# A change to a kernel

A Trainium2 kernel in raw Bass. Each change is traced through the code before it is run; then its result is given, and at the end why.

## The inputs

From the reference program:

~~~python
D_MODEL = 1024
BATCH = 1
SEQ = 512
DEPTH = 1
CHUNK = 64
Q_BLOCK = 128
N_HEADS = 8
QK_NOPE_DIM = 64
QK_ROPE_DIM = 32
V_HEAD_DIM = 64
Q_LORA_RANK = 512
KV_LORA_RANK = 256
MLA_WIDTH = N_HEADS * V_HEAD_DIM
ROPE_THETA = 10000.0
POOL_WINDOWS = (2, 4, 8, 16)
N_POOL_GROUPS = len(POOL_WINDOWS)
POOL_WIDTH = D_MODEL // 2
POOL_GROUP_DIM = POOL_WIDTH // N_POOL_GROUPS
MIX_WIDTH = MLA_WIDTH + POOL_WIDTH
IN_COLS = Q_LORA_RANK + KV_LORA_RANK + QK_ROPE_DIM + POOL_WIDTH
D_FF = 2816
LN_EPS = 1e-5
RMS_EPS = 1e-6
N_SUBLAYERS = 3
ALPHA = (2.0 * DEPTH) ** 0.25
BETA = (8.0 * DEPTH) ** -0.25
kernel_name = "hybrid_mla_multiscale_pool_macaron_deepnorm_adaln"
_drawn_inputs = setup_inputs
def setup_inputs(seed: int = 0) -> dict:
    key = jax.random.key(seed)
    ks = jax.random.split(key, 24)
    f32 = jnp.float32
    def nrm(k, shape, scale):
        return jax.random.normal(k, shape, f32) * scale
    x = jax.random.normal(ks[0], (BATCH, SEQ, D_MODEL), f32)
    c = jax.random.normal(ks[1], (BATCH, D_MODEL), f32)
    offsets = jax.random.randint(ks[2], (BATCH, 1), 0, 1024, dtype=jnp.int32)
    positions = offsets + jnp.arange(SEQ, dtype=jnp.int32)[None, :]
    return {
        'x': x,
        'c': c,
        'positions': positions,
        'ln_in_g': 1.0 + nrm(ks[3], (D_MODEL,), 0.02),
        'ln_in_b': nrm(ks[4], (D_MODEL,), 0.02),
        'w_ada': nrm(ks[5], (DEPTH, D_MODEL, N_SUBLAYERS * 3 * D_MODEL), 0.5 * D_MODEL ** -0.5),
        'b_ada': nrm(ks[6], (DEPTH, N_SUBLAYERS * 3 * D_MODEL), 0.02),
        'ffn1_w_in': nrm(ks[7], (DEPTH, D_MODEL, 2 * D_FF), D_MODEL ** -0.5),
        'ffn1_w_out': nrm(ks[8], (DEPTH, D_FF, D_MODEL), BETA * D_FF ** -0.5),
        'w_in': nrm(ks[9], (DEPTH, D_MODEL, IN_COLS), D_MODEL ** -0.5),
        'q_norm_g': 1.0 + nrm(ks[10], (DEPTH, Q_LORA_RANK), 0.02),
        'kv_norm_g': 1.0 + nrm(ks[11], (DEPTH, KV_LORA_RANK), 0.02),
        'w_uq': nrm(ks[12], (DEPTH, Q_LORA_RANK, N_HEADS * (QK_NOPE_DIM + QK_ROPE_DIM)), Q_LORA_RANK ** -0.5),
        'w_ukv': nrm(ks[13], (DEPTH, KV_LORA_RANK, N_HEADS * (QK_NOPE_DIM + V_HEAD_DIM)), KV_LORA_RANK ** -0.5),
        'pool_w': nrm(ks[14], (DEPTH, N_POOL_GROUPS, POOL_GROUP_DIM, POOL_GROUP_DIM), POOL_GROUP_DIM ** -0.5),
        'pool_b': nrm(ks[15], (DEPTH, N_POOL_GROUPS, POOL_GROUP_DIM), 0.02),
        'pool_scale': 1.0 + nrm(ks[16], (DEPTH, POOL_WIDTH), 0.02),
        'w_out': nrm(ks[17], (DEPTH, MIX_WIDTH, D_MODEL), BETA * MIX_WIDTH ** -0.5),
        'ffn2_w_in': nrm(ks[18], (DEPTH, D_MODEL, 2 * D_FF), D_MODEL ** -0.5),
        'ffn2_w_out': nrm(ks[19], (DEPTH, D_FF, D_MODEL), BETA * D_FF ** -0.5),
        'post_ln_g': 1.0 + nrm(ks[20], (DEPTH, N_SUBLAYERS, D_MODEL), 0.02),
        'post_ln_b': nrm(ks[21], (DEPTH, N_SUBLAYERS, D_MODEL), 0.02),
    }
def setup_inputs(seed=0):
    import zlib
    import numpy as np
    out = dict(_drawn_inputs(seed))
    spreads = {}
    factors = {'ln_in_g': 3.003,
     'ln_in_b': 2.864,
     'b_ada': 5.94,
     'q_norm_g': 8.0,
     'kv_norm_g': 8.0,
     'w_uq': 5.049,
     'pool_b': 8.0,
     'pool_scale': 8.0}
    for name, (base, spread) in spreads.items():
        noise = np.random.default_rng([zlib.crc32(name.encode()), seed]).standard_normal(out[name].shape)
        drawn = base * np.exp(spread * noise) if base else spread * noise
        out[name] = __import__('jax').numpy.asarray(drawn.astype(out[name].dtype))
    for name, factor in factors.items():
        out[name] = (out[name] * factor).astype(out[name].dtype)
    return out
~~~

## The kernel

This version passes the check below. Parts that the changes do not touch are left out, as marked.

~~~python
import math
from contextlib import ExitStack
import numpy as np
import concourse.bass as bass
from concourse import mybir
P = 128
TOK = 512
D = 1024
KD = D // P
D_FF = 2816
FT = D_FF // P
HEADS, NOPE, ROPE, VDIM = 8, 64, 32, 64
QR, KVR = 512, 256
KQ, KKV = QR // P, KVR // P
WINDOWS = (2, 4, 8, 16)
NPG = len(WINDOWS)
PADW = 16
CHUNK = 64
# ... lines 19 to 24 stand in the diff
LEAD = 3
# ... lines 26 to 31 stand in the diff
DOWN = DPM * KD
N_PROJ = 2 + 1 + KQ + NPG
MIX = N_PROJ + 1 + 1 + HEADS // 2 + KD
F1 = 0
F1_DOWN = F1 + UP
MX = F1_DOWN + DOWN
U_KNOPE = MX + N_PROJ
U_V = U_KNOPE + 1
U_UQ = U_V + 1
# ... lines 41 to 45 left out
C_LNG = 0
C_LNB = C_LNG + 4 * KD
C_BADA = C_LNB + 4 * KD
C_QG = C_BADA + 9 * KD
# ... lines 50 to 53 left out
C_SIGN = C_FREQ + 1
C_RCNT = C_SIGN + 1
C_ID = C_RCNT + PADW
COLS = C_ID + P
ADA = 9 * KD
# ... lines 59 to 92 left out
def split_next(base, i):
    if base != F1:
        return base + i + LEAD
    if i < SLOTS:
        return EARLY + i
    return i + LEAD if i + LEAD >= EARLY + SLOTS else None
def up_bank(f, t):
    if f == 0:
        return 2 * t if t < EARLY // 2 else 2 * ((t - EARLY // 2) % 2)
# ... lines 102 to 107 left out
def build(nc, xT, wunits, ada_w, c_rows, pos_rows, cols_dram, pool_w, outT):
    F32, F32R, BF16, I32 = (mybir.dt.float32, mybir.dt.float32r, mybir.dt.bfloat16, mybir.dt.int32)
    ALU, ACT, AX = mybir.AluOpType, mybir.ActivationFunctionType, mybir.AxisListType
    ADD, SUB, MUL = ALU.add, ALU.subtract, ALU.mult
    with ExitStack() as ctx:
        def sb(name, shape, dt=F32, where=ctx):
            return where.enter_context(nc.sbuf_tensor(name, shape, dt))
        def sem(name):
            return ctx.enter_context(nc.semaphore(name))
        cols = sb("cols", [P, COLS])
        mod = sb("mod", [P, ADA])
        modb = sb("modb", [P, ADA])
# ... lines 120 to 123 left out
        h_hi = sb("h_hi", [P, KD, TOK], F32R)
        h_lo = sb("h_lo", [P, KD, TOK], F32R)
        x = sb("x", [P, KD, TOK])
# ... lines 127 to 129 left out
        act_t = sb("act_t", [P, 2, TOK])
        s_sum = sb("s_sum", [P, TOK])
        q_sum = sb("q_sum", [P, TOK])
        sq = sb("sq", [P, 2, TOK])
        var = sb("var", [P, TOK])
        y0 = sb("y0", [P, TOK])
        tmp = sb("tmp", [P, TOK])
        rstd = sb("rstd", [P, TOK])
        shift = sb("shift", [P, TOK])
        scale1 = sb("scale1", [P, 3, KD])
        G = sb("G", [P, 3, KD])
# ... lines 141 to 148 stand in the diff
        ident = cols[:, C_ID:C_ID + P]
        def parts(n, lo, hi):
            if SLOTS <= n < EARLY:
                return w_hi_early[:, n - SLOTS, lo:hi], w_lo_early[:, n - SLOTS, lo:hi]
            return w_hi[:, w_slot(n), lo:hi], w_lo[:, w_slot(n), lo:hi]
        with ExitStack() as start:
            ada_first = sb("ada_first", [P, FIRST_RING, D], F32, start)
# ... lines 156 to 162 stand in the diff
            trstd = sb("trstd", [P, QB], F32, start)
            tshift = sb("tshift", [P, QB], F32, start)
        ffn_ctx = ExitStack()
        a_hi1 = sb("a_hi1", [P, FT, TOK], F32R, ffn_ctx)
        a_lo1 = sb("a_lo1", [P, FT, TOK], F32R, ffn_ctx)
        c_act = sb("c_act", [P, D], F32, ffn_ctx)
# ... lines 169 to 171 left out
        cqn_hi = sb("cqn_hi", [P, KQ, TOK], F32R, mix_ctx)
        cqn_lo = sb("cqn_lo", [P, KQ, TOK], F32R, mix_ctx)
        ckvn_hi = sb("ckvn_hi", [P, KKV, TOK], F32R, mix_ctx)
        ckvn_lo = sb("ckvn_lo", [P, KKV, TOK], F32R, mix_ctx)
        ckv = sb("ckv", [P, KKV, TOK], F32, mix_ctx)
        cq = sb("cq", [P, KQ, TOK], F32, mix_ctx)
        u = sb("u", [P, NPG, PADW + TOK], F32, mix_ctx)
        wsum = sb("wsum", [P, 2, PADW + TOK], F32, mix_ctx)
        Q = sb("Q", [P, HEADS, TOK], F32, mix_ctx)
        K = sb("K", [P, HEADS, TOK], F32, mix_ctx)
        V = sb("V", [P, QB, HEADS * VDIM], F32, mix_ctx)
        pt_even = sb("pt_even", [P, QB, TOK], F32, mix_ctx)
        poolw = sb("poolw", [P, NPG * P], F32, mix_ctx)
        nmax = sb("nmax", [P, HEADS * QB], F32, mix_ctx)
        psums = sb("psums", [P, HEADS * QB], F32, mix_ctx)
        pinv = sb("pinv", [P, HEADS * QB], F32, mix_ctx)
        mix_ctx.close()
        ffn_ctx = ExitStack()
        a_hi2 = sb("a_hi2", [P, FT, TOK], F32R, ffn_ctx)
        a_lo2 = sb("a_lo2", [P, FT, TOK], F32R, ffn_ctx)
        ffn_ctx.close()
        prob = cq
        PT = [pt_even[:, :, :], u[:, :, PADW:PADW + TOK]]
        kr = V[:, 1, :]
        rope_t = tmp
        pos_i = V[:, 0, :].bitcast(I32)
# ... lines 198 to 203 stand in the diff
        s_ada1 = [sem(f"ada_first_loaded{i}") for i in range(FIRST_RING)]
        s_raw = [sem(f"raw_loaded{i}") for i in range(SLOTS)]
        s_ada = [sem(f"ada_loaded{i}") for i in range(2)]
        s_adadone = sem("ada_tiles_done")
        s_cact = sem("c_act_ready")
        s_ones, s_pad = sem("ones_ready"), sem("pad_ready")
        s_hi, s_lo = sem("w_hi_done"), sem("w_lo_done")
        s_used = sem("units_used")
# ... lines 212 to 221 stand in the diff
        s_cc = [sem(f"shift_copied{p}") for p in range(4)]
        s_xs = [sem(f"x_shifted{p}") for p in range(4)]
        s_acc = [sem(f"sums_done{p}") for p in range(4)]
        s_st = [sem(f"stats_done{p}") for p in range(4)]
        s_rq = [sem(f"root_act{p}") for p in range(4)]
        s_rv = [sem(f"root_dve{p}") for p in range(4)]
        s_nx = [sem(f"normal_steps{p}") for p in range(4)]
        s_hf = [sem(f"h_full{p}") for p in range(4)]
        s_hh = [sem(f"h_hi_done{p}") for p in range(4)]
        s_hl = [sem(f"h_lo_done{p}") for p in range(4)]
# ... lines 232 to 256 left out
        T_Q = T_V + QB
        T_PL = T_Q + HEADS
        T_END = T_PL + NPG
        BY = (["a"] * 2 + ["d"] + ["a"] * KQ + ["d"] * NPG + ["ad"] * (HEADS // 2) + ["a"] * QB
# ... lines 261 to 277 left out
        def res_done(p):
            return (s_res[p], KD) if p else (s_tfree, KD)
        def attn_steps():
            n = HEADS * QB
            for k in range(n + 6):
                yield (k, k if k < n else None, k - 1 if 0 <= k - 1 < n else None,
                       k - 3 if 0 <= k - 3 < n else None,
                       (k - 4) // QB if (k - 4) % QB == QB - 1 and 0 <= k - 4 < n else None,
                       (k - 5) // QB if (k - 5) % QB == QB - 1 and 0 <= k - 5 < n else None)
        @block.sync
        def _(sp):
            sp.dma_start(cols[:], cols_dram).then_inc(s_cols, 16)
# ... lines 290 to 293 left out
            sp.dma_start(c_act[:], c_rows).then_inc(s_c, 16)
            def unit(n):
                slot, width = n % SLOTS, unit_width(n)
                if n >= SLOTS:
                    sp.wait_ge(s_lo, n - SLOTS + 1)
                sp.dma_start(raw[:, slot, 0:width], wunits[n][:, 0:width]).then_inc(s_raw[slot], 16)
            def ada(a):
                if a >= 2:
# ... lines 302 to 315 stand in the diff
                unit(n)
            for i in range(RING_TILES - 2):
                if split_next(F1, i) is not None:
                    unit(split_next(F1, i) + SLOTS)
                ada(i + 2)
            for n in range(split_next(F1, RING_TILES - 3) + SLOTS + 1, MX + SLOTS + LEAD):
                unit(n)
            sp.wait_ge(s_adadone, ADA)
# ... lines 324 to 326 left out
            for n in range(MX + SLOTS + LEAD, UNITS):
                unit(n)
            for m in range(KD):
                sp.wait_ge(s_hh[3], m + 1)
# ... lines 331 to 333 left out
        def _(pe):
            mm = nc.tensor.matmul
            def mm3(out, lhs, rhs, first, last):
                (lh, ll), (rh, rl) = lhs, rhs
                mm(out, lh, rh, start=first, stop=False)
                mm(out, lh, rl, start=False, stop=False)
                return mm(out, ll, rh, start=False, stop=last)
            def w(n, col):
                return parts(n, col, col + P)
            def h(k):
                return h_hi[:, k, :], h_lo[:, k, :]
            def first_units(base, p):
                for j in range(3):
                    pe.wait_ge(s_lo, base + j + 1)
                for k in range(KD):
                    pe.wait_ge(s_hh[p], k + 1)
                    for j in range(3):
                        wh, wl = w(base + j, k * P)
                        mm(bank[j][:], wh, h_hi[:, k, :], start=k == 0, stop=False)
                        mm(bank[j][:], wl, h_hi[:, k, :], start=False, stop=False)
                    pe.wait_ge(s_hl[p], k + 1)
                    for j in range(3):
                        wh, _ = w(base + j, k * P)
                        last = mm(bank[j][:], wh, h_lo[:, k, :], start=False, stop=k == KD - 1)
                        if k == KD - 1:
                            last.then_inc(s_used, 1)
            def whole_unit(n, out):
                for k in range(KD):
                    last = mm3(out, w(n, k * P), h(k), k == 0, k == KD - 1)
                last.then_inc(s_used, 1)
            def up(base, f, t, halves=range(2)):
                for j in halves:
                    n = base + 2 * t + j
                    pe.wait_ge(s_lo, n + 1)
                    if j == 0 and t >= 2:
                        pe.wait_ge(s_prod[f], t - 2 if f == 0 and t < EARLY // 2 + 2 else t - 1)
                    whole_unit(n, bank[up_bank(f, t) + j][:])
            def transpose_x(k):
                if k >= 2:
                    pe.wait_ge(s_tfree, k - 1)
                for t in range(QB):
                    last = nc.tensor.transpose(bank[6 + k % 2][:, t * P:(t + 1) * P],
                                               x_tok[:, t, k * P:(k + 1) * P], ident)
                last.then_inc(s_tp, 1)
            def early_units():
                pe.wait_ge(s_cols, 16)
                for k in range(KD):
# ... lines 381 to 395 stand in the diff
                            mm3(bank[k][:], w(k, kk * P), h(kk), kk == 0, False)
                    pe.wait_ge(s_hh[0], k + 1)
                    for j in range(min(k + 1, EARLY)):
# ... lines 399 to 412 stand in the diff
                mm(bank[MEAN][:], ones_t[:], x[:, 0, :], start=True, stop=True).then_inc(s_cm[p], 1)
            def stats_begin(p):
                pe.wait_ge(s_acc[p], 2 * (KD - 2))
                mm(bank[MEAN][:], ones_d[:], s_sum[:], start=True, stop=False)
                mm(bank[SQR][:], ones_d[:], q_sum[:], start=True, stop=False)
            def stats_end(p):
                pe.wait_ge(s_e[p], KD)
                mm(bank[MEAN][:], ones_d[:], x[:, KD - 1, :], start=False, stop=True).then_inc(s_st[p], 1)
                pe.wait_ge(s_sq[p], KD)
                mm(bank[SQR][:], ones_d[:], sq[:, (KD - 1) % 2, :], start=False, stop=True)\
                    .then_inc(s_st[p], 1)
            def down_tile(base, per, p, rhs, k_last, m, ready):
                y = bank[Y0 + m % 2][:]
                for j in range(per):
# ... lines 427 to 430 left out
                    for kk in range(k_last if j == per - 1 else KD):
# ... lines 432 to 438 left out
                        last = mm3(y, w(n, kk * P), rhs(k), k == 0,
                                   j == per - 1 and kk == k_last - 1)
                    last.then_inc(s_used, 1)
# ... lines 442 to 445 left out
            def ffn(base, f, p, a_hi, a_lo):
                if f == 0:
                    early_units()
                    for t in range(EARLY // 2, FT):
# ... lines 450 to 463 left out
            for t in range(3, N_PROJ):
# ... lines 465 to 468 left out
                if t == 4:
                    pe.wait_ge(s_msum, 1)
                    mm(bank[MEAN][:], ones_t[:], s_sum[:], start=True, stop=True).then_inc(s_mst, 1)
                if t == 7:
                    pe.wait_ge(s_msum, KQ)
                    mm(bank[SQR][:], ones_t[:], q_sum[:], start=True, stop=True).then_inc(s_mst, 1)
            pe.wait_ge(s_lo, U_KNOPE + 1)
            pe.wait_ge(s_ll, KKV)
            for j in range(HEADS // 2):
                t = T_KN + j
                emptied(pe, t - 4)
                for k in range(KKV):
                    last = mm3(bank[t % 4][:], w(U_KNOPE, (k * 4 + j) * P),
                               (ckvn_hi[:, k, :], ckvn_lo[:, k, :]), k == 0, k == KKV - 1)
                last.then_inc(s_used if j == HEADS // 2 - 1 else s_grp, 1)
            pe.wait_ge(s_lo, U_V + 1)
            for j in range(QB):
                t = T_V + j
                emptied(pe, t - 4)
                for k in range(KKV):
                    c0 = k * HEADS * VDIM
                    last = mm3(bank[t % 4][:],
# ... lines 491 to 493 left out
                last.then_inc(s_used if j == QB - 1 else s_grp, 1)
            for hd in range(HEADS):
# ... lines 496 to 499 left out
                for k in range(KQ):
                    last = mm3(bank[t % 4][:], w(U_UQ + hd // 2, (hd % 2 * KQ + k) * P),
                               (cqn_hi[:, k, :], cqn_lo[:, k, :]), k == 0, k == KQ - 1)
                last.then_inc(s_used if hd % 2 else s_grp, 1)
# ... lines 504 to 512 left out
            for step, k, _, kt, hv, _ in attn_steps():
# ... lines 514 to 520 left out
                if kt is not None:
# ... lines 522 to 528 left out
                    for j in range(i + 1):
                        last = nc.tensor.transpose(out[:, j * P:(j + 1) * P],
                                                   prob[:, kt % 3, j * P:(j + 1) * P], ident)
                    last.then_inc(s_t, 1)
                if hv is not None:
                    pe.wait_ge(s_te, QB * (hv + 1))
# ... lines 535 to 537 left out
                    for j in range(QB):
                        last = mm(bank[hv // 2 % 2][r0:r0 + VDIM, j * P:],
                                  V[:, j, hv * VDIM:(hv + 1) * VDIM], PT[hv % 2][:, j, j * P:],
                                  start=j == 0, stop=j == QB - 1)
                    last.then_inc(s_pv, 1)
# ... lines 543 to 545 left out
        def act_hi(act, n):
            slot, width = n % SLOTS, unit_width(n)
            act.wait_ge(s_raw[slot], 16 * (n // SLOTS + 1))
            if n >= EARLY:
                act.wait_ge(s_used, w_before(n))
            nc.scalar.activation(parts(n, 0, width)[0], raw[:, slot, 0:width], ACT.Copy)\
                .then_inc(s_hi, 1)
        def dve_lo(dve, n):
# ... lines 554 to 556 left out
            nc.vector.tensor_tensor(lo, raw[:, slot, 0:width], hi.bitcast(F32), SUB).then_inc(s_lo, 1)
        @block.scalar
        def _(act):
            fn = nc.scalar.activation
            def root(p, mean_at):
                act.wait_ge(s_st[p], mean_at)
                fn(tmp[:], bank[MEAN][:], ACT.Square).then_inc(s_rq[p], 1)
                act.wait_ge(s_rv[p], 1)
                fn(y0[:], var[:], ACT.Ln).then_inc(s_rq[p], 1)
                act.wait_ge(s_rq[p], 2)
                fn(y0[:], y0[:], ACT.Exp, scale=-0.5).then_inc(s_rq[p], 1)
            def preload(n, func):
                act.wait_ge(s_ones, 3)
                fn(unused[:, n:n + 1], halfpi[:], func)
            def h_split(p):
                for m in range(KD):
                    act.wait_ge(s_hf[p], m + 1)
                    fn(h_hi[:, m, :], act_t[:, m % 2, :], ACT.Copy).then_inc(s_hh[p], 1)
            def square(p, m):
                if m == 0:
                    return
                if m == 1:
                    act.wait_ge(s_xs[p], 1)
                    fn(q_sum[:], x[:, 0, :], ACT.Square).then_inc(s_sq[p], 1)
# ... lines 581 to 583 left out
                fn(sq[:, m % 2, :], x[:, m, :], ACT.Square).then_inc(s_sq[p], 1)
            def up(base, f, a_hi):
                for t in range(FT + 1):
                    if t < FT and split_next(base, 2 * t) is not None:
                        act_hi(act, split_next(base, 2 * t))
                    if t >= 1:
                        act.wait_ge(s_prod[f], t)
                        fn(a_hi[:, t - 1, :], act_t[:, (t - 1) % 2, :], ACT.Copy).then_inc(s_ah[f], 1)
                    if t < FT:
# ... lines 593 to 595 left out
                        fn(act_t[:, t % 2, :], bank[up_bank(f, t)][:], ACT.Silu).then_inc(s_silu[f], 1)
                        if split_next(base, 2 * t + 1) is not None:
                            act_hi(act, split_next(base, 2 * t + 1))
            def ffn(base, f, p, a_hi):
                up(base, f, a_hi)
                for m in range(KD):
                    for j in range(DPM):
                        n = base + UP + DPM * m + j + LEAD
                        if j == DPM - 1 and m < KD - 1:
                            square(p, m)
                        if n < UNITS:
                            act_hi(act, n)
                preload(2 + f, ACT.Ln)
                square(p, KD - 1)
# ... lines 610 to 636 stand in the diff
                act.wait_ge(s_used, MX + t + 1)
                fn(dst, bank[t % 4][:], ACT.Copy)
                fn(sq_dst, bank[t % 4][:], ACT.Square).then_inc(s_eva, 1)
                act_hi(act, MX + t + LEAD)
            def rms_root(which):
                act.wait_ge(s_mv, 4 * which + 1)
                fn(y0[:], var[:], ACT.Ln).then_inc(s_ma, 1)
                act.wait_ge(s_ma, 2 * which + 1)
                fn(y0[:], y0[:], ACT.Exp, scale=-0.5).then_inc(s_ma, 1)
            latent(0, ckv[:, 0, :], s_sum[:])
            latent(1, ckv[:, 1, :], sq[:, 0, :])
            act_hi(act, MX + 2 + LEAD)
# ... lines 649 to 653 left out
            for j in range(KKV):
                act.wait_ge(s_full, j + 1)
                fn(ckvn_hi[:, j, :], ckv[:, j, :], ACT.Copy).then_inc(s_lh, 1)
            act.wait_ge(s_msum, 2)
            latent(6, cq[:, 3, :], sq[:, 1, :])
            act_hi(act, MX + 7 + LEAD)
            rms_root(1)
            for j in range(KQ):
                act.wait_ge(s_full, KKV + j + 1)
                fn(cqn_hi[:, j, :], cq[:, j, :], ACT.Copy).then_inc(s_lh, 1)
            act_hi(act, MX + 8 + LEAD)
            act_hi(act, MX + 9 + LEAD)
            act_hi(act, MX + 10 + LEAD)
            for j in range(HEADS // 2):
                t = T_KN + j
                group_ready(act, t)
                fn(K[0:NOPE, 2 * j, :], bank[t % 4][0:NOPE, :], ACT.Copy).then_inc(s_eva, 1)
            act_hi(act, U_KNOPE + LEAD)
            act.wait_ge(s_rope, ROPE_STEPS)
            fn(rope_t[64:96, :], r1[64:96, :], ACT.Abs).then_inc(s_ropet, 1)
            act.wait_ge(s_ropet, 1)
            act.wait_ge(s_cols, 16)
            fn(rope_t[64:96, :], rope_t[64:96, :], ACT.Sin, scale=-1.0,
               bias=halfpi[64:96, :]).then_inc(s_ropet, 1)
            fn(rope_t[96:128, :], r1[96:128, :], ACT.Sin,
               scale=cols[96:128, C_SIGN:C_SIGN + 1]).then_inc(s_ropet, 1)
            for j in range(QB):
# ... lines 681 to 684 left out
                fn(V[:, j, :], bank[t % 4][:], ACT.Copy).then_inc(s_eva, 1)
# ... lines 686 to 688 left out
            for hd in range(HEADS):
                t = T_Q + hd
                group_ready(act, t)
                fn(Q[0:NOPE, hd, :], bank[t % 4][0:NOPE, :], ACT.Copy).then_inc(s_eva, 1)
                if hd % 2:
                    act_hi(act, U_UQ + hd // 2 + LEAD)
            for g in range(NPG):
                act.wait_ge(s_evd, sum("d" in b for b in BY[:T_PL + g + 1]))
                fn(h_hi[:, HEADS // 2 + g, :], act_t[:, g % 2, :], ACT.Copy).then_inc(s_ph, 1)
            for step, k, _, kt, _, hm in attn_steps():
                if k is not None:
# ... lines 700 to 703 left out
                    fn(prob[:, k % 3, 0:(i + 1) * P], bank[4 + k % 3][:, 0:(i + 1) * P], ACT.Exp,
                       bias=nmax[:, k:k + 1], accum_out=psums[:, k:k + 1]).then_inc(s_exp, 1)
                if kt is not None:
# ... lines 707 to 710 left out
                    fn(PT[hd % 2][:, 0:i + 1, i * P:(i + 1) * P],
                       bank[7 if kt % 2 == 0 else 3][:, 0:(i + 1) * P]
                       .rearrange("p (j n) -> p j n", n=P), ACT.Copy).then_inc(s_te, 1)
                if hm is not None:
                    act.wait_ge(s_pv, hm + 1)
                    r0 = VDIM * (hm % 2)
                    fn(h_hi[r0:r0 + VDIM, hm // 2, :], bank[hm // 2 % 2][r0:r0 + VDIM, :],
                       ACT.Copy).then_inc(s_mh, 1)
            for m in range(KD):
                act_hi(act, U_OUT + m + LEAD)
# ... lines 721 to 727 left out
            for m in range(KD):
                act.wait_ge(s_nx[3], 2 * m + 2)
                fn(x[:, m, :], x[:, m, :], ACT.Identity, scale=cols[:, C_LNG + 3 * KD + m:C_LNG + 3 * KD + m + 1],
                   bias=cols[:, C_LNB + 3 * KD + m:C_LNB + 3 * KD + m + 1]).then_inc(s_hh[3], 1)
        @block.vector
        def _(dve):
            tt, ts, stt, cp = (nc.vector.tensor_tensor, nc.vector.tensor_scalar,
                               nc.vector.scalar_tensor_tensor, nc.vector.tensor_copy)
            junk_ring = var[:].bitcast(BF16)
            junks = [var[:].bitcast(BF16), tmp[:].bitcast(BF16)]
            def ada(slot_ap, loaded, t, prev_done, junk=junk_ring):
                dve.wait_ge(*loaded)
                if prev_done is not None:
                    dve.wait_ge(s_adadone, prev_done)
                stt(junk, slot_ap, 1.0, c_act[:], MUL, MUL, accum_out=mod[:, t:t + 1])\
                    .then_inc(s_adadone, 1)
            def ada_ring_tile(a):
                ada(ada_ring[:, a % 2, :], (s_ada[a % 2], 16 * (a // 2 + 1)), ADA_FIRST + a, ADA_FIRST + a)
            ncol = [0]
            def col(ins):
                ins.then_inc(s_col, 1)
                ncol[0] += 1
                dve.wait_ge(s_col, ncol[0])
            def c8(c):
                return cols[:, c:c + KD]
            def add_bias(a, b):
                col(tt(modb[:, a:b], mod[:, a:b], cols[:, C_BADA + a:C_BADA + b], ADD))
            def derive_in(s):
                sh, sc = 3 * KD * s, 3 * KD * s + KD
                add_bias(sh, sh + 2 * KD)
                col(ts(scale1[:, s, :], modb[:, sc:sc + KD], 1.0, None, ADD))
# ... lines 759 to 774 stand in the diff
                stt(tmp[:], tmp[:], -0.5, var[:], MUL, MUL).then_inc(s_rv[p], 1)
                dve.wait_ge(s_rv[p], 3)
                stt(rstd[:], tmp[:], 1.5, y0[:], ADD, MUL).then_inc(s_rv[p], 1)
                dve.wait_ge(s_rv[p], 4)
                stt(shift[:], bank[MEAN][:], -1.0, rstd[:], MUL, MUL).then_inc(s_rv[p], 1)
            def h_full(p, m):
                dve.wait_ge(s_nx[p], 2 * m + 2)
                if m >= 2:
                    dve.wait_ge(s_hl[p], m - 1)
                ts(act_t[:, m % 2, :], x[:, m, :], G[:, p, m:m + 1], B[:, p, m:m + 1], MUL, ADD)\
                    .then_inc(s_hf[p], 1)
            def normalise(p, h_too=True):
                dve.wait_ge(s_rv[p], 4)
                def a(m):
                    tt(x[:, m, :], x[:, m, :], rstd[:], MUL).then_inc(s_nx[p], 1)
                def b(m):
                    if m == 0:
                        dve.wait_ge(s_rv[p], 5)
                    dve.wait_ge(s_nx[p], 2 * m + 1)
                    tt(x[:, m, :], x[:, m, :], shift[:], ADD).then_inc(s_nx[p], 1)
# ... lines 795 to 801 left out
            def residual(p, m, ready_at):
# ... lines 803 to 810 left out
                stt(x[:, m, :], bank[Y0 + m % 2][:], gate[:, p - 1, m:m + 1], x[:, m, :], MUL, ADD)\
                    .then_inc(s_e[p], 1)
            def product(base, f, t):
                dve.wait_ge(s_silu[f], t + 1)
                dve.wait_ge(s_used, base + 2 * t + 2)
                tt(act_t[:, t % 2, :], act_t[:, t % 2, :], bank[up_bank(f, t) + 1][:], MUL)\
                    .then_inc(s_prod[f], 1)
            def ffn(base, f, p):
# ... lines 819 to 827 left out
                if f == 0:
                    dve.wait_ge(s_adadone, ADA_FIRST + 2 * FT)
# ... lines 830 to 832 left out
                for m in range(KD):
# ... lines 834 to 841 left out
                            ada_ring_tile(a)
                    if f == 0 and m == KD - 3:
                        dve.wait_ge(s_adadone, ADA)
                        derive_in(2)
                        derive_gate(2)
# ... lines 847 to 860 stand in the diff
                nroot[0] += 1
                dve.wait_ge(s_tv, nroot[0])
            rt(ts(tvar[:], meanvar[:, :, 1], LN_EPS, None, ADD))
            rt(ts(ttmp[:].bitcast(I32), tvar[:].bitcast(I32), 1, None, ALU.logical_shift_right))
            rt(ts(trstd[:].bitcast(I32), ttmp[:].bitcast(I32), -1.0, float(ROOT_MAGIC), MUL, ADD))
            for i in range(ROOT_NEWTON):
                rt(tt(ttmp[:], trstd[:], trstd[:], MUL))
                rt(stt(ttmp[:], ttmp[:], -0.5, tvar[:], MUL, MUL))
# ... lines 869 to 886 stand in the diff
            def lo_after(n):
                dve_lo(dve, n + LEAD)
            def rms_newton(which, src, scale):
                dve.wait_ge(s_mst, which + 1)
                b = 4 * which
                ts(var[:], src, scale, RMS_EPS, MUL, ADD).then_inc(s_mv, 1)
                dve.wait_ge(s_ma, 2 * which + 2)
                tt(tmp[:], y0[:], y0[:], MUL).then_inc(s_mv, 1)
                dve.wait_ge(s_mv, b + 2)
                stt(tmp[:], tmp[:], -0.5, var[:], MUL, MUL).then_inc(s_mv, 1)
                dve.wait_ge(s_mv, b + 3)
                stt(rstd[:], tmp[:], 1.5, y0[:], ADD, MUL).then_inc(s_mv, 1)
# ... lines 899 to 907 left out
            def nearest(dst, src, scale):
                rp(ts(dst, src, scale, MAGIC, MUL, ADD))
                rp(ts(dst, dst, -MAGIC, None, ADD))
            def reduce_angle(r):
                nearest(turns, r, 1.0 / (2.0 * math.pi))
                for part in TWO_PI_PARTS:
                    rp(stt(r, turns, -part, r, MUL, ADD))
            def rope_angles():
                dve.wait_ge(s_pos, 16)
                rp(cp(ang, pos_i))
                rp(ts(ang, ang, cols[:, C_FREQ:C_FREQ + 1], None, MUL))
                nearest(k1, ang, 2.0 ** -12)
                rp(stt(r1, k1, -2.0 ** 12, ang, MUL, ADD))
                nearest(k2, k1, 2.0 ** -10)
                rp(stt(k1, k2, -2.0 ** 10, k1, MUL, ADD))
            def rope_high_parts():
                rp(ts(r2, k1, PI12_PARTS[0], None, MUL))
                reduce_angle(r2)
                rp(stt(r2, k1, PI12_PARTS[1], r2, MUL, ADD))
                rp(ts(r3, k2, PI22_PARTS[0], None, MUL))
                reduce_angle(r3)
                rp(stt(r3, k2, PI22_PARTS[1], r3, MUL, ADD))
            def rope_sum():
                rp(tt(r1, r1, r2, ADD))
                rp(tt(r1, r1, r3, ADD))
# ... lines 933 to 956 left out
            for j in range(KQ):
                stt(cq[:, j, :], cq[:, j, :], qg[:, j:j + 1], rstd[:], MUL, MUL).then_inc(s_full, 1)
# ... lines 959 to 970 left out
            tt(kr[64:128, :], kr[64:128, :], rope_t[64:128, :], MUL).then_inc(s_krp, 1)
            dve.wait_ge(s_krp, 1)
            cp(act_t[64:96, 0, :], kr[96:128, :]).then_inc(s_krp, 1)
            dve.wait_ge(s_krp, 2)
            tt(act_t[64:96, 1, :], act_t[64:96, 0, :], kr[64:96, :], ADD).then_inc(s_krp, 1)
            lo_after(U_V)
            for hd in range(HEADS):
# ... lines 978 to 984 left out
                tt(Q[64:96, hd, :], b[64:96, :], rope_t[64:96, :], MUL).then_inc(s_qp, 1)
                tt(act_t[64:96, hd % 2, :], b[96:128, :], rope_t[96:128, :], MUL).then_inc(s_evd, 1)
                if hd % 2:
                    lo_after(U_UQ + hd // 2)
            for g in range(NPG):
# ... lines 990 to 995 left out
                ts(act_t[:, g % 2, :], bank[t % 4][:], cols[:, C_PB + g:C_PB + g + 1],
                   cols[:, C_PS + g:C_PS + g + 1], ADD, MUL).then_inc(s_evd, 1)
            for step, k, kn, _, _, hm in attn_steps():
                if k is not None:
                    i = k % QB
# ... lines 1001 to 1006 left out
                if kn is not None:
                    i = kn % QB
# ... lines 1009 to 1012 left out
                    ts(pr, pr, pinv[:, kn:kn + 1], None, MUL).then_inc(s_p, 1)
                if hm is not None:
                    dve.wait_ge(s_mh, hm + 1)
                    r0 = VDIM * (hm % 2)
                    tt(h_lo[r0:r0 + VDIM, hm // 2, :], bank[hm // 2 % 2][r0:r0 + VDIM, :],
                       h_hi[r0:r0 + VDIM, hm // 2, :].bitcast(F32), SUB).then_inc(s_ml, 1)
            for m in range(KD):
                lo_after(U_OUT + m)
                residual(2, m, U_OUT + m + 1)
            root(2, 2)
            normalise(2)
            ffn(F2, 1, 3)
# ... lines 1025 to 1043 stand in the diff
                    .then_inc(s_hl[p], 1)
            def h_split(p):
# ... lines 1046 to 1052 stand in the diff
                tt(a_lo[:, t, :], act_t[:, t % 2, :], a_hi[:, t, :].bitcast(F32), SUB)\
                    .then_inc(s_al[f], 1)
            def sums(p):
                pool.wait_ge(s_cc[p], 1)
                pool.wait_ge(*res_done(p - 1))
                for m in range(KD):
                    tt(x[:, m, :], x[:, m, :], shift[:], SUB).then_inc(s_xs[p], 1)
                for m in range(1, KD - 1):
                    pool.wait_ge(s_e[p], m + 1)
                    if m == 1:
                        pool.wait_ge(s_xs[p], 1)
                        tt(s_sum[:], x[:, 0, :], x[:, 1, :], ADD).then_inc(s_acc[p], 1)
                    else:
                        pool.wait_ge(s_acc[p], 2 * m - 2)
                        tt(s_sum[:], s_sum[:], x[:, m, :], ADD).then_inc(s_acc[p], 1)
                    pool.wait_ge(s_sq[p], m + 1)
                    tt(q_sum[:], q_sum[:], sq[:, m % 2, :], ADD).then_inc(s_acc[p], 1)
            def ffn(f, p, a_hi, a_lo):
                for t in range(FT):
                    a_split(f, a_hi, a_lo, t)
                sums(p)
            nc.gpsimd.memset(ones_t[:], 1.0 / P).then_inc(s_ones, 1)
# ... lines 1075 to 1085 stand in the diff
            nc.gpsimd.memset(u[:, :, 0:PADW], 0.0).then_inc(s_pad, 1)
            pool.wait_ge(s_eva, 2)
            tt(s_sum[:], s_sum[:], sq[:, 0, :], ADD).then_inc(s_msum, 1)
            pool.wait_ge(s_eva, 4)
            tt(q_sum[:], q_sum[:], sq[:, 1, :], ADD).then_inc(s_msum, 1)
            for j in range(KKV):
                pool.wait_ge(s_lh, j + 1)
                tt(ckvn_lo[:, j, :], ckv[:, j, :], ckvn_hi[:, j, :].bitcast(F32), SUB)\
                    .then_inc(s_ll, 1)
            for j in (2, 3):
                pool.wait_ge(s_eva, 3 + j)
                pool.wait_ge(s_msum, j)
                tt(q_sum[:], q_sum[:], sq[:, j % 2, :], ADD).then_inc(s_msum, 1)
# ... lines 1099 to 1103 left out
            def windows(g):
                pool.wait_ge(s_pad, 1)
                pool.wait_ge(s_evd, 2 + g)
                src, end = u[:, g, :], PADW + TOK
                for d in range(g + 1):
                    s, dst = 1 << d, wsum[:, d % 2, :]
                    win(tt(dst[:, 2 * s - 1:end], src[:, 2 * s - 1:end], src[:, s - 1:end - s], ADD))
                    src = dst
                wn, mean = WINDOWS[g], wsum[:, (g + 1) % 2, :]
                win(ts(mean[:, PADW:], src[:, PADW:], 1.0 / wn, 0.0, MUL, ADD))
                win(tt(mean[:, PADW:PADW + wn], src[:, PADW:PADW + wn],
                       cols[:, C_RCNT:C_RCNT + wn], MUL))
                win(tt(u[:, g, PADW:], mean[:, PADW:], u[:, g, PADW:], SUB))
                assert nwin[0] == POOLED[g]
            windows(0)
            for j in range(KQ):
                pool.wait_ge(s_lh, KKV + j + 1)
                tt(cqn_lo[:, j, :], cq[:, j, :], cqn_hi[:, j, :].bitcast(F32), SUB).then_inc(s_ll, 1)
            for g in range(1, NPG):
                windows(g)
            for hd in range(HEADS):
                pool.wait_ge(s_evd, sum("d" in b for b in BY[:T_Q + hd + 1]))
                tt(Q[64:96, hd, :], Q[64:96, hd, :], act_t[64:96, hd % 2, :], ADD).then_inc(s_q, 1)
            for g in range(NPG):
                pool.wait_ge(s_ph, g + 1)
                tt(h_lo[:, HEADS // 2 + g, :], act_t[:, g % 2, :],
                   h_hi[:, HEADS // 2 + g, :].bitcast(F32), SUB).then_inc(s_pl, 1)
# ... lines 1131 to 1133 left out
def kernel(**inputs):
# ... lines 1135 to 1170 left out
    cols = np.concatenate([
# ... lines 1172 to 1191 left out
~~~

## The check

Each version is built for the chip and then run in the instruction-level simulator with its race detector on. The run must end, and the outputs must be finite and agree with the reference within bounds. A version can fail by a data race, a semaphore race, a deadlock, NaN or inf, wrong values, a read of memory that it has not written, or a refusal by the build. The simulator fills memory that was never written with NaN and refuses most reads of bytes that still belong to an earlier tile.

## Change 1, to the kernel above

~~~diff
--- before.py
+++ after.py
@@ -19,6 +19,7 @@
 QB = TOK // P
 ALPHA = 2.0 ** 0.25
 LN_EPS, RMS_EPS = 1e-5, 1e-6
+SUM_EPS = LN_EPS / ALPHA ** 2
 SM_SCALE = (NOPE + ROPE) ** -0.5
 MASKED = -3.0e38
 SLOTS = 4
@@ -26,6 +27,7 @@
 EARLY = 6
 FIRST_RING = 12
 X_LOADS = 4
+BN_PARTS = 2
 UNIT = KD * P
 UP = 2 * FT
 DPM = 3
@@ -141,8 +143,9 @@
         B0 = scale1
         B = sb("B", [P, 3, KD])
         gate = sb("gate", [P, 3, KD])
-        ag = sb("ag", [P, 3, KD])
-        ab = sb("ab", [P, 3, KD])
+        mod_pair = sb("mod_pair", [P, KD, 2])
+        bias_pair = sb("bias_pair", [P, KD, 2])
+        first_col = sb("first_col", [P, KD, 2])
         ones_t = sb("ones_t", [P, P])
         ones_d = sb("ones_d", [P, P])
         margin = sb("margin", [P, 16])
@@ -156,7 +159,7 @@
             x_tok = sb("x_tok", [P, QB, D], F32, start)
             w_hi_early = sb("w_hi_early", [P, EARLY - SLOTS, UNIT], F32R, start)
             w_lo_early = sb("w_lo_early", [P, EARLY - SLOTS, UNIT], F32R, start)
-            bn6 = sb("bn6", [P, QB, 2, 6], F32, start)
+            bn6 = sb("bn6", [P, QB, BN_PARTS, 6], F32, start)
             meanvar = sb("meanvar", [P, QB, 2], F32, start)
             tvar = sb("tvar", [P, QB], F32, start)
             ttmp = sb("ttmp", [P, QB], F32, start)
@@ -198,6 +201,7 @@
         ang, turns, k1, k2, r1, r2, r3 = (Q[:, j, :] for j in range(7))
         bank = [ctx.enter_context(nc.psum_tensor(f"bank{b}", [P, TOK], F32)) for b in range(8)]
         Y0, MEAN, SQR = 4, 6, 7
+        TOKEN_BANK = [(6, 7, 0, 1), (2, 3, 4, 5)]
         s_cols, s_pos = sem("cols_loaded"), sem("pos_loaded")
         s_c, s_poolw = sem("c_loaded"), sem("poolw_loaded")
         s_x = [sem(f"x_loaded{i}") for i in range(X_LOADS)]
@@ -212,10 +216,10 @@
         s_col = sem("derived_columns")
         s_out = sem("out_stored")
         s_bn, s_tv = sem("x_stats"), sem("x_root")
-        s_xna, s_xnd = sem("x_normal_act"), sem("x_normal_dve")
+        s_xna = sem("x_normal")
         s_tok = sem("x_token_major")
         s_tp, s_tfree = sem("x_transposed"), sem("x_copied")
-        s_fc, s_agb = sem("first_columns"), sem("residual_columns")
+        s_fc, s_bp = sem("first_columns"), sem("bias_pairs")
         s_e = [sem(f"e_done{p}") for p in range(4)]
         s_sq = [sem(f"sq_done{p}") for p in range(4)]
         s_cm = [sem(f"tile0_mean{p}") for p in range(4)]
@@ -302,14 +306,14 @@
                     sp.wait_ge(s_adadone, ADA_FIRST + a - 1)
                 sp.dma_start(ada_ring[:, a % 2, :], ada_w[ADA_FIRST + a]).then_inc(s_ada[a % 2], 16)
             for k in range(KD):
+                if k < EARLY:
+                    unit(k)
                 for i, t in enumerate((KD + k, k)):
                     a = 2 * k + i
                     if a >= FIRST_RING:
                         sp.wait_ge(s_adadone, a - FIRST_RING + 1)
                     sp.dma_start(ada_first[:, a % FIRST_RING, :], ada_w[t])\
                         .then_inc(s_ada1[a % FIRST_RING], 16)
-                if k < EARLY:
-                    unit(k)
             for a in range(2):
                 ada(a)
             for n in range(EARLY, EARLY + SLOTS):
@@ -381,15 +385,22 @@
                     if k % (KD // X_LOADS) == 0:
                         pe.wait_ge(s_x[k * X_LOADS // KD], 16)
                     for t in range(QB):
-                        last = nc.tensor.transpose(bank[2 * t + k // 4][:, k % 4 * P:(k % 4 + 1) * P],
+                        last = nc.tensor.transpose(bank[TOKEN_BANK[k // 4][t]][:, k % 4 * P:(k % 4 + 1) * P],
                                                    x[:, k, t * P:(t + 1) * P], ident)
                         if k % 4 == 3:
                             last.then_inc(s_tok, 1)
                 pe.wait_ge(s_xna, QB)
-                pe.wait_ge(s_xnd, QB)
-                transpose_x(0)
-                transpose_x(1)
+                for k in range(KD // 2):
+                    transpose_x(k)
                 for k in range(KD - 1):
+                    if k == 2:
+                        pe.wait_ge(s_xna, 2 * QB)
+                    if k >= 2 and k + 2 < KD:
+                        transpose_x(k + 2)
+                    if k:
+                        pe.wait_ge(s_hl[0], k)
+                        for j in range(min(k, EARLY)):
+                            mm(bank[j][:], w(j, (k - 1) * P)[0], h_lo[:, k - 1, :], start=False, stop=False)
                     if k < EARLY:
                         pe.wait_ge(s_lo, k + 1)
                         for kk in range(k):
@@ -399,14 +410,9 @@
                         wh, wl = w(j, k * P)
                         mm(bank[j][:], wh, h_hi[:, k, :], start=k == 0, stop=False)
                         mm(bank[j][:], wl, h_hi[:, k, :], start=False, stop=False)
-                    if k + 2 < KD:
-                        transpose_x(k + 2)
-                    pe.wait_ge(s_hl[0], k + 1)
-                    for j in range(min(k + 1, EARLY)):
-                        mm(bank[j][:], w(j, k * P)[0], h_lo[:, k, :], start=False, stop=False)
-                pe.wait_ge(s_hh[0], KD)
                 pe.wait_ge(s_hl[0], KD)
                 for j in range(EARLY):
+                    mm(bank[j][:], w(j, (KD - 2) * P)[0], h_lo[:, KD - 2, :], start=False, stop=False)
                     mm3(bank[j][:], w(j, (KD - 1) * P), h(KD - 1), False, True).then_inc(s_used, 1)
             def shift_mean(p):
                 pe.wait_ge(s_e[p], 1)
@@ -610,27 +616,35 @@
                 root(p, 1)
             act.wait_ge(s_c, 16)
             fn(c_act[:], c_act[:], ACT.Silu).then_inc(s_cact, 1)
+            act_hi(act, 0)
+            def normal(t, i):
+                fn(x_tok[:, t, i * TOK:(i + 1) * TOK], bank[TOKEN_BANK[i][t]][:], ACT.Identity,
+                   scale=trstd[:, t:t + 1], bias=tshift[:, t:t + 1]).then_inc(s_xna, 1)
+            def affine(k):
+                act.wait_ge(s_tp, k + 1)
+                fn(x[:, k, :], bank[6 + k % 2][:], ACT.Identity, scale=cols[:, C_LNG + k:C_LNG + k + 1],
+                   bias=cols[:, C_LNB + k:C_LNB + k + 1]).then_inc(s_tfree, 1)
             act.wait_ge(s_tv, ROOT_STEPS)
-            for t in (0, 2):
-                for i in range(2):
-                    fn(x_tok[:, t, i * TOK:(i + 1) * TOK], bank[2 * t + i][:], ACT.Identity,
-                       scale=trstd[:, t:t + 1], bias=tshift[:, t:t + 1]).then_inc(s_xna, 1)
-            act_hi(act, 0)
+            for t in range(QB):
+                normal(t, 0)
+            affine(0)
+            affine(1)
             for k in range(KD):
-                b = bank[6 + k % 2]
-                act.wait_ge(s_tp, k + 1)
-                act.wait_ge(s_fc, 4 * k + 4)
+                act.wait_ge(s_fc, k + 1)
+                act.wait_ge(s_tfree, k + 1)
                 if k >= 2:
                     act.wait_ge(s_hl[0], k - 1)
-                fn(act_t[:, k % 2, :], b[:], ACT.Identity, scale=G[:, 0, k:k + 1],
-                   bias=B[:, 0, k:k + 1]).then_inc(s_hf[0], 1)
+                fn(act_t[:, k % 2, :], x[:, k, :], ACT.Identity, scale=first_col[:, k, 0:1],
+                   bias=first_col[:, k, 1:2]).then_inc(s_hf[0], 1)
                 act.wait_ge(s_hf[0], k + 1)
                 fn(h_hi[:, k, :], act_t[:, k % 2, :], ACT.Copy).then_inc(s_hh[0], 1)
-                act.wait_ge(s_agb, 2)
-                fn(x[:, k, :], b[:], ACT.Identity, scale=ag[:, 0, k:k + 1],
-                   bias=ab[:, 0, k:k + 1]).then_inc(s_tfree, 1)
                 if k + 1 < EARLY:
                     act_hi(act, k + 1)
+                if k < 2:
+                    normal(2 * k, 1)
+                    normal(2 * k + 1, 1)
+                if k + 2 < KD:
+                    affine(k + 2)
             ffn(F1, 0, 1, a_hi1)
             h_split(1)
             def latent(t, dst, sq_dst):
@@ -759,16 +773,14 @@
                 col(tt(G[:, s, :], scale1[:, s, :], c8(C_LNG + s * KD), MUL))
                 col(tt(B0[:, s, :], scale1[:, s, :], c8(C_LNB + s * KD), MUL))
                 col(tt(B[:, s, :], B0[:, s, :], modb[:, sh:sh + KD], ADD))
-                col(ts(ag[:, s, :], c8(C_LNG + s * KD), ALPHA, None, MUL))
-                col(ts(ab[:, s, :], c8(C_LNB + s * KD), ALPHA, None, MUL))
             def derive_gate(s):
                 g = 3 * KD * s + 2 * KD
                 add_bias(g, g + KD)
-                col(ts(gate[:, s, :], modb[:, g:g + KD], 1.0 if s == 1 else 0.5, None, MUL))
+                col(ts(gate[:, s, :], modb[:, g:g + KD], (1.0 if s == 1 else 0.5) / ALPHA, None, MUL))
             def root(p, both_at):
                 dve.wait_ge(s_st[p], both_at)
                 dve.wait_ge(s_rq[p], 1)
-                stt(var[:], bank[SQR][:], LN_EPS, tmp[:], ADD, SUB).then_inc(s_rv[p], 1)
+                stt(var[:], bank[SQR][:], SUM_EPS, tmp[:], ADD, SUB).then_inc(s_rv[p], 1)
                 dve.wait_ge(s_rq[p], 3)
                 tt(tmp[:], y0[:], y0[:], MUL).then_inc(s_rv[p], 1)
                 dve.wait_ge(s_rv[p], 2)
@@ -847,14 +859,14 @@
                 residual(p, KD - 1, base + UP + DPM * KD)
                 root(p, 2)
                 normalise(p, h_too=p < 3)
-            for i in range(2):
+            for i in range(BN_PARTS):
                 for t in range(QB):
                     dve.wait_ge(s_tok, QB * i + t + 1)
-                    nc.vector.bn_stats(bn6[:, t, i, :], bank[2 * t + i][:]).then_inc(s_bn, 1)
+                    nc.vector.bn_stats(bn6[:, t, i, :], bank[TOKEN_BANK[i][t]][:]).then_inc(s_bn, 1)
             for t in range(QB):
-                dve.wait_ge(s_bn, QB + t + 1)
+                dve.wait_ge(s_bn, (BN_PARTS - 1) * QB + t + 1)
                 nc.vector.bn_aggr(meanvar[:, t, :], bn6[:, t, :, :]).then_inc(s_bn, 1)
-            dve.wait_ge(s_bn, 3 * QB)
+            dve.wait_ge(s_bn, (BN_PARTS + 1) * QB)
             nroot = [0]
             def rt(ins):
                 ins.then_inc(s_tv, 1)
@@ -869,18 +881,26 @@
                 rt(stt(trstd[:], ttmp[:], 1.5, trstd[:], ADD, MUL))
             rt(stt(tshift[:], meanvar[:, :, 0], -1.0, trstd[:], MUL, MUL))
             assert nroot[0] == ROOT_STEPS
-            for t in (1, 3):
+            dve.wait_ge(s_cact, 1)
+            def first_low(k):
+                dve.wait_ge(s_hh[0], k + 1)
+                tt(h_lo[:, k, :], act_t[:, k % 2, :], h_hi[:, k, :].bitcast(F32), SUB).then_inc(s_hl[0], 1)
+            dve.wait_ge(s_bp, 2)
+            for k in range(KD):
                 for i in range(2):
-                    ts(x_tok[:, t, i * TOK:(i + 1) * TOK], bank[2 * t + i][:], trstd[:, t:t + 1],
-                       tshift[:, t:t + 1], MUL, ADD).then_inc(s_xnd, 1)
-            dve.wait_ge(s_cact, 1)
-            for k in range(KD):
-                for i, t in enumerate((KD + k, k)):
                     a = 2 * k + i
-                    ada(ada_first[:, a % FIRST_RING, :], (s_ada1[a % FIRST_RING], 16 * (a // FIRST_RING + 1)),
-                        t, a - 1 if a >= 2 else None, junks[a % 2])
+                    dve.wait_ge(s_ada1[a % FIRST_RING], 16 * (a // FIRST_RING + 1))
+                    if a >= 2:
+                        dve.wait_ge(s_adadone, a - 1)
+                    stt(junks[a % 2], ada_first[:, a % FIRST_RING, :], 1.0, c_act[:], MUL, MUL,
+                        accum_out=mod_pair[:, k, i:i + 1]).then_inc(s_adadone, 1)
+                dve.wait_ge(s_adadone, 2 * k + 2)
+                tt(first_col[:, k, :], mod_pair[:, k, :], bias_pair[:, k, :], ADD).then_inc(s_fc, 1)
                 if k < EARLY:
                     dve_lo(dve, k)
+                if k:
+                    first_low(k - 1)
+            first_low(KD - 1)
             dve.wait_ge(s_cols, 16)
             col(ts(qg[:], cols[:, C_QG:C_QG + KQ], SM_SCALE, None, MUL))
             ffn(F1, 0, 1)
@@ -1025,19 +1045,6 @@
         @block.gpsimd
         def _(pool):
             tt, ts = nc.gpsimd.tensor_tensor, nc.gpsimd.tensor_scalar
-            def first_columns(k):
-                c0, done = 4 * k, s_fc
-                sc, sh = KD + k, k
-                pool.wait_ge(s_adadone, 2 * k + 2)
-                ts(scale1[:, 0, k:k + 1], mod[:, sc:sc + 1], 1.0, cols[:, C_BADA + sc:C_BADA + sc + 1],
-                    ADD, ADD).then_inc(done, 1)
-                tt(modb[:, sh:sh + 1], mod[:, sh:sh + 1], cols[:, C_BADA + sh:C_BADA + sh + 1], ADD)\
-                    .then_inc(done, 1)
-                pool.wait_ge(done, c0 + 2)
-                tt(G[:, 0, k:k + 1], scale1[:, 0, k:k + 1], cols[:, C_LNG + k:C_LNG + k + 1], MUL)\
-                    .then_inc(done, 1)
-                ts(B[:, 0, k:k + 1], scale1[:, 0, k:k + 1], cols[:, C_LNB + k:C_LNB + k + 1],
-                    modb[:, sh:sh + 1], MUL, ADD).then_inc(done, 1)
             def h_low(p, m):
                 pool.wait_ge(s_hh[p], m + 1)
                 tt(h_lo[:, m, :], act_t[:, m % 2, :], h_hi[:, m, :].bitcast(F32), SUB)\
@@ -1046,7 +1053,9 @@
                 for m in range(KD):
                     h_low(p, m)
                 for m in range(KD):
-                    ts(x[:, m, :], x[:, m, :], ag[:, p, m:m + 1], ab[:, p, m:m + 1], MUL, ADD)\
+                    c = p * KD + m
+                    ts(x[:, m, :], x[:, m, :], cols[:, C_LNG + c:C_LNG + c + 1],
+                       cols[:, C_LNB + c:C_LNB + c + 1], MUL, ADD)\
                         .then_inc(s_res[p], 1)
             def a_split(f, a_hi, a_lo, t):
                 pool.wait_ge(s_ah[f], t + 1)
@@ -1075,11 +1084,8 @@
             nc.gpsimd.memset(ones_d[:], 1.0 / D).then_inc(s_ones, 1)
             nc.gpsimd.memset(halfpi[:], math.pi / 2).then_inc(s_ones, 1)
             pool.wait_ge(s_cols, 16)
-            ts(ag[:, 0, :], cols[:, C_LNG:C_LNG + KD], ALPHA, 0.0, MUL, ADD).then_inc(s_agb, 1)
-            ts(ab[:, 0, :], cols[:, C_LNB:C_LNB + KD], ALPHA, 0.0, MUL, ADD).then_inc(s_agb, 1)
-            for k in range(KD):
-                first_columns(k)
-                h_low(0, k)
+            ts(bias_pair[:, :, 0], cols[:, C_BADA + KD:C_BADA + 2 * KD], 1.0, 0.0, ADD, ADD).then_inc(s_bp, 1)
+            ts(bias_pair[:, :, 1], cols[:, C_BADA:C_BADA + KD], 1.0, 0.0, MUL, ADD).then_inc(s_bp, 1)
             ffn(0, 1, a_hi1, a_lo1)
             h_split(1)
             pool.wait_ge(s_hl[1], KD)
~~~

### Trace

1. The diff in order.
- Constants: `SUM_EPS`, `BN_PARTS = 2`.
- SBUF: `ag` and `ab` go; `mod_pair`, `bias_pair`, `first_col` (each [P, 8, 2]) come. `bn6` keeps its shape.
- `TOKEN_BANK`: token-major halves move to banks 6,7,0,1 and 2,3,4,5.
- Semaphores: `s_xnd` and `s_agb` go, `s_bp` comes, and `s_fc` counts one per column.
- SP: `unit(k)` goes ahead of the ada pair.
- PE: four x transposes up front, and the h_lo products lag by one.
- ACT: `normal` on eight halves, `affine` into `x`, `act_t` built from `x`.
- DVE: gate divided by ALPHA, new eps, pair columns, and `first_low` taken over from Pool.
- Pool: `first_columns` and first-stage `h_low` go, `bias_pair` comes, and `h_split` scales from `cols`.

2. Space. Removed: 2 × 96 = 192 bytes per partition. Added: 3 × 64 = 192. Nothing grows.

3. Algebra. LN(ALPHA·x + g·y) with eps equals LN(x + (g/ALPHA)·y) with eps/ALPHA². Is every piece changed together? `gate` carries `/ ALPHA` for each s, `root` uses `SUM_EPS`, ACT writes unscaled `x`, and Pool's `h_split` uses plain gains at `c = p * KD + m`, where `ag[:, p]` had LNG + s·KD. The input norm keeps `LN_EPS` in `tvar`. Consistent.

4. Token-major transposes. At k=3, t=0..3 brings `s_tok` to 1..4 (banks 6,7,0,1); k=7 brings 5..8 (banks 2,3,4,5). DVE waits `QB * i + t + 1`, so i=0,t=0 reads bank 6 at 1, and i=1,t=3 reads bank 5 at 8. PE is then writing other banks. `bn_aggr` waits 4+t+1 and the final wait is 12, equal to 8+4 increments. The counts agree.

5. `normal` and bank reuse. ACT waits `s_tv` ROOT_STEPS, hence all bn reads have ended. `normal(t, 0)` brings `s_xna` to 4; PE waits for 4 before `transpose_x(0)` writes bank 6. Transposes 0..3 read x_tok columns 0..511, exactly half 0. `transpose_x(2)` waits `s_tfree` 1, from `affine(0)`, which needs only `s_tp` 1; `transpose_x(3)` waits 2, from `affine(1)`. ACT issues both before its main loop, so PE gets through.
Could a matmul hit a bank still holding half 1? PE k=0 writes bank 0 and k=1 writes banks 0 and 1, both half 0 and already read. k=2 writes bank 2 after `pe.wait_ge(s_xna, 2 * QB)`; ACT reads banks 2,3 at its k=0 and 4,5 at its k=1. Banks 3,4,5 come later still. No collision. `transpose_x(4)` reads columns from 512 after the same wait.

6. Can the engines lock? ACT k=0 needs `s_fc` 1 and `s_tfree` 1. DVE k=0 needs ada tiles 0 and 1, `s_cact`, `s_bp` 2, then `dve_lo(0)` after `act_hi(0)`, issued by ACT beforehand. DVE k=1 runs `dve_lo(1)`, whose high part is ACT's `act_hi(1)` at ACT k=0, then `first_low(0)` on `s_hh` 1. ACT k=2 waits `s_hl` 1: met.
ACT k=2 ends in `affine(4)`, needing `s_tp` 5 from PE k=2. PE needs `s_xna` 8 (ACT k=1), `s_tfree` 3 (`affine(2)` at ACT k=0), and earlier `s_hl` 1, `s_lo` 2, `s_hh` 2. All come from earlier work.
Middle trip: DVE k=4 does `dve_lo(4)` after `act_hi(4)` at ACT k=3, whose raw data is SP `unit(4)` after `s_lo` 1; ACT k=3 wants `s_hl` 2, from `first_low(1)` at DVE k=2. Last trips: ACT k=7 wants `s_fc` 8, `s_tfree` 8 (`affine(7)` at ACT k=5, after `transpose_x(7)` at PE k=5, which wants `s_tfree` 6) and `s_hl` 6, from DVE k=6. DVE then ends in `first_low(7)`. No cycle.

7. SP order. `unit(4)` now precedes ada tiles 8 and 9 and `unit(5)` tiles 10 and 11, waiting `s_lo` 1 and 2. Those need ada tiles 0..3, issued at k=0,1. Tiles 12..15 wait `s_adadone` 1..4. Nothing waits backwards.

8. The PE products. Does each unit j get every h_lo[k] once? Unit 0: `start` at k=0, h_lo[0] at k=1, up to h_lo[5] at k=6, h_lo[6] and tile 7 in the tail. Unit 3: at k=3, `range(min(k, EARLY))` is 0..2, so it is excluded, and its `mm3` over kk=0..2 supplies h_lo[0..2]; at k=4 it gets h_lo[3]. Unit 5: mm3 supplies 0..4, k=6 gives 5, the tail 6 and 7. `mm3` reads h_lo[k-1] after `s_hl` k. Only kk=0 or k=0 starts a group. The interleaved transposes go to banks 6 and 7, and per the Trainium skill's "PSUM — Partial Sum Buffer" a first matmul clears bits only in its own bank, so groups in banks 0..5 keep theirs.
The removed final `s_hh` wait is covered: `first_low(7)` itself waits `s_hh` 8 before raising `s_hl` to 8.

9. First columns. SP loads `(KD + k, k)`, so i=0 is scale and i=1 shift. `bias_pair` 0 is b_ada[8..15]+1 and 1 is b_ada[0..7]; Pool waited `s_cols`. The sum waits `s_adadone` 2k+2 and raises `s_fc` to k+1, on which ACT waits. `junks[a % 2]` is reused after `s_adadone` a-1, which covers tile a-2. ACT reads `x[:, k]` after `s_tfree` k+1, its own increment. The result is LN(x)·(1+scale)+shift. Same-engine read-after-write gets its semaphore, as the skill's "VectorE: DVE Perf Modes" requires.

10. `act_t` reuse. ACT k=2 rewrites slot 0 after `s_hl` 1; that DVE read itself followed `s_hh` 1, so the ACT copy has ended too.
ACT `affine` reads `cols` with no direct wait. Its `s_tp` wait follows PE's `pe.wait_ge(s_cols, 16)`, so that is ordered. Its write over `x` follows the input transposes through `s_tv`, `s_bn` and `s_tok` 8.

11. Removed state. G, B, scale1 and modb of sublayer 0, and mod columns 0..15, are no longer written. The printed `h_full` runs for p≥1, and `derive_gate` reads columns from 16 for s=0. Left-out lines could name these or `s_agb`; they are not judged.
`res_done(0)` is `s_tfree` 8, and eight affines supply it. Residual writes to `x` come behind PE work that waited `s_hl` 8, so after ACT's reads.

12. Start region under a_hi1/a_lo1. ada_first spans bytes 0..49152, x_tok 49152..65536. The first a_hi1 write waits `s_prod`, issued by DVE after `s_adadone` 16 and behind `s_used`, so the ada reads and x_tok transposes have ended. `a_lo` writes come behind `s_ah`, which ACT raises after all its `normal` reads of trstd. Ordered.

13. Operand rules. Pool touches only SBUF; DVE's F32R output for h_lo has the form of `dve_lo`; ACT's [P, 1] columns from `first_col` are aligned fp32.

14. Weighing. No printed line yields a fault. The riskiest new access is PE's write of bank 2 and onward while ACT drains token-major half 1, closed by `pe.wait_ge(s_xna, 2 * QB)` at k == 2. The remaining doubt is in left-out lines that might use removed names or counts. The forecast is a pass.

Verdict before the run: it passes the check (chance of passing: 88 in 100).

### Result

The version passed the check.

## Why change 1 passed

A near version failed with a data race:

~~~text
PsumBankConflict: PSUM bank conflict (core 0): Activation READ(bank7) and the earlier PE WRITE(bank7) both use PSUM bank 7, partitions 0-31, and nothing orders them: the earlier instruction is PE instruction #48 and engine Activation is only synchronized with PE instructions through #44.
Prior Instruction I-585 :  PE Matmult out=[dt.float32@bank7_set+384:[[512, 128], [1, 128]]] in=[dt.float32@cols_set+168:[[296, 128], [1, 128]], dt.float32@x_tok_set+3456:[[4096, 128], [1, 128]]] start_tensor_calc=True stop_tensor_calc=True is_transpose=True tile_size=(128, 128) tile_position=(0, 0)  update:S[x_transposed]++1
[cut]
~~~

From that version to this one:

~~~diff
--- before.py
+++ after.py
@@ -202,4 +202,5 @@
         bank = [ctx.enter_context(nc.psum_tensor(f"bank{b}", [P, TOK], F32)) for b in range(8)]
         Y0, MEAN, SQR = 4, 6, 7
+        TOKEN_BANK = [(6, 7, 0, 1), (2, 3, 4, 5)]
         s_cols, s_pos = sem("cols_loaded"), sem("pos_loaded")
         s_c, s_poolw = sem("c_loaded"), sem("poolw_loaded")
@@ -385,5 +386,5 @@
                         pe.wait_ge(s_x[k * X_LOADS // KD], 16)
                     for t in range(QB):
-                        last = nc.tensor.transpose(bank[2 * t + k // 4][:, k % 4 * P:(k % 4 + 1) * P],
+                        last = nc.tensor.transpose(bank[TOKEN_BANK[k // 4][t]][:, k % 4 * P:(k % 4 + 1) * P],
                                                    x[:, k, t * P:(t + 1) * P], ident)
                         if k % 4 == 3:
@@ -393,4 +394,8 @@
                     transpose_x(k)
                 for k in range(KD - 1):
+                    if k == 2:
+                        pe.wait_ge(s_xna, 2 * QB)
+                    if k >= 2 and k + 2 < KD:
+                        transpose_x(k + 2)
                     if k:
                         pe.wait_ge(s_hl[0], k)
@@ -406,8 +411,4 @@
                         mm(bank[j][:], wh, h_hi[:, k, :], start=k == 0, stop=False)
                         mm(bank[j][:], wl, h_hi[:, k, :], start=False, stop=False)
-                    if k < KD // 2:
-                        if k == 0:
-                            pe.wait_ge(s_xna, 2 * QB)
-                        transpose_x(k + KD // 2)
                 pe.wait_ge(s_hl[0], KD)
                 for j in range(EARLY):
@@ -618,5 +619,5 @@
             act_hi(act, 0)
             def normal(t, i):
-                fn(x_tok[:, t, i * TOK:(i + 1) * TOK], bank[2 * t + i][:], ACT.Identity,
+                fn(x_tok[:, t, i * TOK:(i + 1) * TOK], bank[TOKEN_BANK[i][t]][:], ACT.Identity,
                    scale=trstd[:, t:t + 1], bias=tshift[:, t:t + 1]).then_inc(s_xna, 1)
             def affine(k):
@@ -862,5 +863,5 @@
                 for t in range(QB):
                     dve.wait_ge(s_tok, QB * i + t + 1)
-                    nc.vector.bn_stats(bn6[:, t, i, :], bank[2 * t + i][:]).then_inc(s_bn, 1)
+                    nc.vector.bn_stats(bn6[:, t, i, :], bank[TOKEN_BANK[i][t]][:]).then_inc(s_bn, 1)
             for t in range(QB):
                 dve.wait_ge(s_bn, (BN_PARTS - 1) * QB + t + 1)
~~~

The easiest place to break is the four early `transpose_x` calls, which write banks 6 and 7 after only `pe.wait_ge(s_xna, QB)`. That wait covers the four `normal(t, 0)` reads, so no unread half-1 data may sit in those banks.

`TOKEN_BANK = [(6, 7, 0, 1), (2, 3, 4, 5)]` ensures this. Half 0, read before the wait passes, occupies 6, 7, 0 and 1; half 1 occupies 2 to 5. Matmuls touch only banks 0 and 1 at k=0 and k=1, and `pe.wait_ge(s_xna, 2 * QB)` at `k == 2` precedes the first write of bank 2.

The near version used `bank[2 * t + i]`, putting `normal(3, 1)` on bank 7. Its wait for 8 came only at k=0, after `transpose_x(1)` and `transpose_x(3)` had been issued. The message's PE write reads `x_tok_set+3456`, which is 3·1024 + 3·128, so t=3, k=3: `transpose_x(3)` into `bank7_set+384`. The Activation read is likely `normal(3, 1)`, as `affine(1)` must precede that transpose and `affine(3)` waits for it. By the code, these transposes also overwrite the half-1 data in bank 7.

The rule is the message's: two engines on one PSUM bank and partitions need an order. The Trainium skill's PSUM page states the same per bank and quadrant.

On a chip. No chip run of this version is shown, and a pass in the simulator leaves that open.

The trace in hindsight. The forecast was right. Steps 4 and 5 decided it: they placed half 0 in banks 6, 7, 0, 1 and half 1 in banks 2 to 5, and step 5 tied `s_xna` 4 to the early transposes and 8 to the first write of bank 2. Step 14 names bank 2 as riskiest; the near run shows bank 7 was the other half of that risk, which step 5 had closed.

Step 11 is false in part: "modb of sublayer 0" is "no longer written". The removed `first_columns` wrote only modb columns 0 to 7; `derive_gate` with s=0 still writes columns 16 to 23, though its call is not printed.

Step 11 left removed names in unprinted lines open; the pass settles that none broke this run.

To carry over. When PSUM writes are placed behind a wait that counts only some of the reads of staged data, list which bank each remaining unread piece occupies and check that none is written before the wait that covers its read.
